# A change to a kernel

A Trainium2 kernel in raw Bass. Each change is traced through the code before it is run; then its result is given, and at the end why.

## The inputs

From the reference program:

~~~python
D_MODEL = 2048
BATCH = 1
SEQ = 128
DEPTH = 2
DEC_BATCH = 1
DEC_SEQ = 128
PAST_LEN = 128
GRID_W = 64
HEAD_DIM = 128
CONV_CH = 512
CONV_WIDTH = 31
GLOB_HEADS = 6
GLOB_KV = 2
WIN_HEADS = 6
WIN_KV = 2
WINDOW = 128
Q_BLOCK = 128
D_FF = 4 * D_MODEL
ROPE_THETA = 10000.0
NORM_EPS = 1e-6
NEG_INF = -1e30
GLOB_Q = GLOB_HEADS * HEAD_DIM
GLOB_KVW = GLOB_KV * HEAD_DIM
WIN_Q = WIN_HEADS * HEAD_DIM
WIN_KVW = WIN_KV * HEAD_DIM
MIX_WIDTH = CONV_CH + GLOB_Q + WIN_Q
IN_WIDTH = 2 * CONV_CH + GLOB_Q + 2 * GLOB_KVW + WIN_Q + 2 * WIN_KVW
IN_SPLITS = tuple(int(v) for v in np.cumsum(
    [2 * CONV_CH, GLOB_Q, GLOB_KVW, GLOB_KVW, WIN_Q, WIN_KVW])[:])
kernel_name = 'hybrid_dit_conv_gqa_swa_step'
_drawn_inputs = setup_inputs
def setup_inputs(seed: int = 0) -> dict:
    key = jax.random.key(seed)
    ks = jax.random.split(key, 32)
    f32 = jnp.float32
    n = lambda i, shape, s: jax.random.normal(ks[i], shape, f32) * s
    cache_g = (DEC_BATCH, DEPTH, PAST_LEN, GLOB_KV, HEAD_DIM)
    cache_w = (DEC_BATCH, DEPTH, PAST_LEN, WIN_KV, HEAD_DIM)
    return {
        'x_prompt': n(0, (BATCH, SEQ, D_MODEL), 1.0),
        'x_sample': n(1, (DEC_BATCH, DEC_SEQ, D_MODEL), 1.0),
        'cache_glob_k': n(2, cache_g, 1.0),
        'cache_glob_v': n(3, cache_g, 1.0),
        'cache_win_k': n(4, cache_w, 1.0),
        'cache_win_v': n(5, cache_w, 1.0),
        'c': n(6, (DEC_BATCH, D_MODEL), 1.0),
        'c_ctx': n(7, (D_MODEL,), 1.0),
        'w_ada': n(8, (DEPTH, D_MODEL, 6 * D_MODEL), 0.5 * D_MODEL ** -0.5),
        'b_ada': n(9, (DEPTH, 6 * D_MODEL), 0.02),
        'g_attn': 1.0 + n(10, (DEPTH, D_MODEL), 0.02),
        'g_mlp': 1.0 + n(11, (DEPTH, D_MODEL), 0.02),
        'w_in': n(12, (DEPTH, D_MODEL, IN_WIDTH), D_MODEL ** -0.5),
        'conv_w': n(13, (DEPTH, CONV_WIDTH, CONV_CH), CONV_WIDTH ** -0.5),
        'conv_b': n(14, (DEPTH, CONV_CH), 0.02),
        'conv_ln_g': 1.0 + n(15, (DEPTH, CONV_CH), 0.02),
        'conv_ln_b': n(16, (DEPTH, CONV_CH), 0.02),
        'q_norm_g': 1.0 + n(17, (DEPTH, HEAD_DIM), 0.02),
        'k_norm_g': 1.0 + n(18, (DEPTH, HEAD_DIM), 0.02),
        'sink': n(19, (DEPTH, WIN_HEADS), 0.5),
        'w_out': n(20, (DEPTH, MIX_WIDTH, D_MODEL), MIX_WIDTH ** -0.5),
        'w_mlp1': n(21, (DEPTH, D_MODEL, D_FF), D_MODEL ** -0.5),
        'w_mlp2': n(22, (DEPTH, D_FF, D_MODEL), D_FF ** -0.5),
        'g_final': 1.0 + n(23, (D_MODEL,), 0.02),
    }
def setup_inputs(seed=0):
    import zlib
    import numpy as np
    out = dict(_drawn_inputs(seed))
    spreads = {}
    factors = {'cache_glob_k': 3.886,
     'cache_glob_v': 3.067,
     'cache_win_k': 3.541,
     'cache_win_v': 2.909,
     'g_attn': 2.922,
     'g_mlp': 4.827,
     'conv_b': 8.0,
     'conv_ln_g': 30.106,
     'conv_ln_b': 29.945,
     'q_norm_g': 23.333,
     'k_norm_g': 2.83,
     'sink': 64.0,
     'g_final': 22.8}
    for name, (base, spread) in spreads.items():
        noise = np.random.default_rng([zlib.crc32(name.encode()), seed]).standard_normal(out[name].shape)
        drawn = base * np.exp(spread * noise) if base else spread * noise
        out[name] = __import__('jax').numpy.asarray(drawn.astype(out[name].dtype))
    for name, factor in factors.items():
        out[name] = (out[name] * factor).astype(out[name].dtype)
    return out
~~~

## The kernel

This version passes the check below. Parts that the changes do not touch are left out, as marked.

~~~python
import numpy as np
import concourse.bass as bass
from concourse import mybir
f32 = mybir.dt.float32
f32r = mybir.dt.float32r
ALU = mybir.AluOpType
ACT = mybir.ActivationFunctionType
AX = mybir.AxisListType
P = 128
S = 2
D = 2048
KT = D // P
TOK = S * P
DEPTH = 2
# ... lines 15 to 20 left out
HEADS = 6
KV = 2
GROUP = HEADS // KV
DFF = 4 * D
CHUNKS = DFF // D
SCALE = float(P) ** -0.5
IN, OUT, UP, DOWN = 7, 4, 4, 4
PAIRS_LAYER = IN + OUT + CHUNKS * (UP + DOWN)
PAIRS = DEPTH * PAIRS_LAYER
BANKS = 6 * D // 512
VECTORS = 6
MIX_STEPS = 1 + 2 * HEADS
ACT2_LAYER = MIX_STEPS + KT * CHUNKS
RES_LAYER = KT * (1 + CHUNKS)
UNROLL_K = 4
IN_COLS = ((0, 512), (256, 768), (1792, 1024), (1280, 1536), (2048, 3072), (2304, 2560), (2816, 3328))
CONV_TILES = ((0, 4), (2, 6))
KG, QG, VG, KW, VW = 0, 2, 8, 10, 6
ZQ_TILES = {2: (KG, QG), 3: (QG + 2, QG + 4), 4: (VG, KW), 5: (8, 2), 6: (4, VW)}
WIN_Q = (8, 9, 2, 3, 4, 5)
# ... lines 41 to 49 stand in the diff
QUARTERS = 4
OPEN_HALVES = 5
OPEN_STEPS = 4 * OPEN_HALVES
OPEN_UNITS = 2
QUARTER_EVENTS = QUARTERS - 2
UNITS_FIRST = {18: 2, 22: 3, 26: 3, 30: 3, 34: 3, 38: 3, 42: 3, 46: 3, 50: 3, 52: 1, 54: 3}
UNITS_SECOND = {6: 2, 14: 3, 18: 3, 26: 3, 30: 3, 36: 2, 38: 3, 42: 2, 46: 3, 50: 3, 54: 3}
# ... lines 57 to 69 left out
PRE_SLOTS = 8
# ... lines 71 to 81 left out
def build(nc, t):
    at = [DMA_SCRATCH + 256]
    def place(name, shape, dt, offset=None):
        size = 4 * int(np.prod(shape[1:]))
        if offset is None:
# ... lines 87 to 92 stand in the diff
    hs = place("hs", [P, KT, 2 * TOK], f32r)
    act2_at = at[0]
    act2 = place("act2", [P, KT, 2 * TOK], f32r)
    raw = place("raw", [P, 4, 8, 256], f32)
    hi = place("hi", [P, 4, 4, 256], f32r)
    lo = place("lo", [P, 4, 4, 256], f32r)
    ada = place("ada", [P, 2, D], f32)
    zq_at = at[0]
# ... lines 101 to 103 left out
    tmp = place("tmp", [P, 2, TOK], f32)
    tsum_at = at[0]
    tsum = place("tsum", [P, 2, TOK], f32)
    thid_at = at[0]
    thid = place("thid", [P, 2, TOK], f32)
    rows = place("rows", [P, 512], f32)
# ... lines 110 to 124 stand in the diff
    sinks = place("sinks", [P, DEPTH, HEADS], f32)
    nsinks = place("nsinks", [P, DEPTH, HEADS], f32)
    scalars = place("scalars", [P, 4], f32)
    eps, eps_sum, warm = scalars[:, 0:1], scalars[:, 1:2], scalars[:, 2:3]
    kq_std = place("kq_std", [P, 2 * KV + 2 * HEADS], f32)
    mx = place("mx", [P, 2 * HEADS, S], f32)
    nb = place("nb", [P, 2 * HEADS, S], f32)
    rsum = place("rsum", [P, 2 * HEADS, S], f32)
    esink = place("esink", [P, 2 * HEADS, S], f32)
    rinv = place("rinv", [P, 2 * HEADS, S], f32)
    assert at[0] <= 229368, at[0]
    xtok = place("xtok", [P, S, D], f32, hs_at)
    tok_ssq = ssq[:, 0:S]
# ... lines 138 to 142 left out
    pre = [pre_a[:, n] for n in range(4)] + [pre_q[:, n] for n in range(2)] + [ada[:, n] for n in range(2)]
    vrows = place("vrows", [P, DEPTH, 3, P], f32, zq_at + 16384)
    ring_q = place("ring_q", [P, 2, D], f32, zq_at)
    ring = [ada[:, 0], ada[:, 1], ring_q[:, 0], ring_q[:, 1], thin[:, :]]
# ... lines 147 to 152 stand in the diff
    rot = place("rot", [P, 2, TOK], f32, act2_at + 4096)
    std = place("std", [P, TOK], f32, act2_at + 6144)
    rstd = place("rstd", [P, TOK], f32, act2_at + 7168)
# ... lines 156 to 161 left out
    psum = nc.alloc_psum_tensor("bank", [P, 8, 512], f32)
    pb = [psum[:, n, :] for n in range(8)]
# ... lines 164 to 180 left out
    folded, pick_set = sem("folded"), sem("pick_set")
    hi_ready = sem("hi_ready")
    lo_ready = sem("lo_ready")
    half_used = sem("half_used")
# ... lines 185 to 196 left out
    ada_used, rows_ready = sem("ada_used"), sem("rows_ready")
    modps_ready, mods_done = sem("modps_ready"), sem("mods_done")
# ... lines 199 to 209 left out
    turn_ready, turn_drained = sem("turn_ready"), sem("turn_drained")
# ... lines 211 to 218 left out
    def walk(eng, layer, pair, stage, mixers):
        n = layer * PAIRS_LAYER
        a = layer * BANKS
        first, final = layer == 0, layer == DEPTH - 1
        stage("norm1", 0)
        mixers(layer)
        n += IN
        for i in range(1, OUT):
            pair("out", n + i, i, -1, a + 16 + i if first else None, False)
        stage("norm2", 0)
        n += OUT
        for c in range(CHUNKS):
            m = n + (UP + DOWN) * c
            for i in range(UP):
                pair("up", m + i, i, c, a + 20 + i if c == 0 else None, False)
            closing = c == CHUNKS - 1
            if closing:
                stage("clear", c)
            for i in range(DOWN):
                pair("down", m + UP + i, i, c, None, final and closing and i == DOWN - 1)
    def mixer_vector(layer):
        return layer * VECTORS + (2 if layer == 0 else 3)
    def units_behind(l, step):
        plan = UNITS_SECOND if l else UNITS_FIRST
        done = 2 if l else OPEN_UNITS
        done += sum(plan[x] for x in plan if x < step)
        return [done + u for u in range(plan.get(step, 0))]
    def event(v):
        return v + QUARTER_EVENTS
    def chunk_place(n, o):
        if 8 * n + o < OPEN_STEPS:
            q, c = divmod(o, OPEN_HALVES)
            return ((2 * q + (c - 1) // 2) % 3, (c - 1) % 2) if c else (3, q % 2)
        if isinstance(n, int) and (n + o // 8) % PAIRS_LAYER == IN:
# ... lines 253 to 259 left out
    def chunk_loads(n, o):
        if 8 * n + o < OPEN_STEPS:
            q, c = divmod(o, OPEN_HALVES)
            return (2 * q + (c - 1) // 2) // 3 + 1 if c else q // 2 + 1
        return n + o // 8 + 1
    def unit_slot(v, k):
        if v == THIN_VECTOR:
            return (1, 4)[k % 2]
        if v in WIDE_VECTORS:
            return (k + 2 * (v == WIDE_VECTORS[0])) % 4
        return (0, 1, 4)[k % 3]
    def units_of(v):
        return S if v in FOLDED else KT
    def used_before(v):
        return sum(units_of(w) for w in range(v))
    def slot_uses(v, k):
        return [(w, j) for w in range(PRE_JOBS // 4, v + 1) if w not in FOLDED for j in range(KT if w < v else k)
                if unit_slot(w, j) == unit_slot(v, k)]
    def slot_freed(v, k):
# ... lines 279 to 281 left out
        return used_before(w) + j + 1
    def units_landed(v, k):
        return len(slot_uses(v, k)) + 1
# ... lines 285 to 296 stand in the diff
        return next((v for units in last for v, k in units if k == units_of(v) - 1), None)
    def vectors_done(layer, vector):
        return event(layer * VECTORS + in_order(layer, vector // KT) + 1)
    def in_order(layer, vector):
        return FIRST_ORDER[vector] if layer == 0 else vector
    def q_rstd(h):
        return kq_std[:, 2 * KV + 2 * h:2 * KV + 2 * h + 2]
    def out_columns(e, m):
        first = e % 2 * TOK if e >= HEADS else 0
        return pb[5][:, first:first + m * TOK].rearrange("p (m q) -> p m q", m=m)
# ... lines 307 to 312 stand in the diff
    def ssq_base(layer, c):
        return norm_before(layer, c) * (KT - 1)
    def squared_tiles(layer, c):
        return norm_before(layer, c) * (KT - 1)
    def sums_left_out(layer, kind):
        return 2 * (2 * layer + (kind in ("up", "down"))) + 2 * OPEN_HALVES
    def squares_kept(kind, c):
        return kind == "out" or c == CHUNKS - 1
    def closes_norm(kind, i, c, g):
        return g == 1 and squares_kept(kind, c) and i == (OUT if kind == "out" else DOWN) - 1 and kind != "up"
    def follows_norm(kind, i, c):
        return kind == "up" and i == 0 and c == 0
# ... lines 325 to 328 left out
    with block:
        @block.sync
        def _(sp):
# ... lines 332 to 338 left out
            w_pre = t["w_ada"][0].rearrange("(p k) (m n) -> p k m n", k=KT, m=VECTORS)
            for u in range(4 * PRE_JOBS):
                q, kk = divmod(u, 8)
                after(sp, ada_used, u - PRE_SLOTS + 1)
                unit = pre[u % PRE_SLOTS].rearrange("p (k m n) -> p k m n", k=2, m=2)
                for m in range(2):
                    sp.dma_start(unit[:, :, m, :], w_pre[:, 2 * kk:2 * kk + 2, m, 512 * q:512 * q + 512])\
                      .then_inc(pre_landed[u % PRE_SLOTS], 16)
                for j in OPEN_LOADS.get(u, ()):
# ... lines 348 to 354 left out
            for l in range(DEPTH):
                w_of = {"out": t["w_out"][l], "up": t["w_mlp1"][l], "down": t["w_mlp2"][l]}
                def load(s, src):
                    sp.dma_start(raw[:, s, :, :], src.rearrange("(k p) n -> p k n", p=P)).then_inc(raw_landed[s], 16)
                def load_mixers(l):
                    n = l * PAIRS_LAYER
                    for p in range(OPEN_HALVES // 2 if l == 0 else 0, IN):
                        for s in range(4):
# ... lines 363 to 365 left out
                            load(s, t["w_in"][l][(s % 2) * (D // 2):(s % 2 + 1) * (D // 2),
                                                 IN_COLS[p][s // 2]:IN_COLS[p][s // 2] + 256])
                    for s in (0, 2, 1, 3):
                        sp.wait_ge(lo_ready, 8 * (n + IN) + 2 * s - 6)
                        load(s, t["w_out"][l][(s % 2) * (D // 2):(s % 2 + 1) * (D // 2),
                                              (s // 2) * 256:(s // 2 + 1) * 256])
                def load_pair(kind, n, i, c, a, last, w_of=w_of):
                    first_col = (i + UP * c if kind == "up" else i) * 512
                    first_row = c * D if kind == "down" else 0
                    for s in range(4):
                        after(sp, lo_ready, 8 * n - 8 + (3, 7, 4, 8)[s] if kind == "out" and i == 1
                              else 8 * n + 2 * s - 6)
                        load(s, w_of[kind][bass.ds(first_row + (s % 2) * (D // 2), D // 2),
# ... lines 379 to 387 left out
            sp.wait_ge(kv_stored, DEPTH * 4 * 16)
        @block.gpsimd
        def _(pool):
            def vector(l, v):
                src = t["w_ada"][l].rearrange("(p k) n -> p k n", k=KT)
                m = in_order(l, v % VECTORS)
                for k in range(KT):
                    slot = unit_slot(v, k)
                    if slot in (2, 3) and k < 4:
                        pool.wait_ge(half_used, 8 * (l * PAIRS_LAYER + IN + 1))
                    else:
                        pool.wait_ge(ada_used, slot_freed(v, k))
                    pool.dma_start(ring[slot], src[:, k, m * D:(m + 1) * D]).then_inc(ada_landed[slot], 16)
            def thin_load(k):
                slot = unit_slot(THIN_VECTOR, k)
                pool.wait_ge(ada_used, slot_freed(THIN_VECTOR, k))
                pool.dma_start(ring[slot], w_ada(THIN_VECTOR)[:, k, :]).then_inc(ada_landed[slot], 16)
            def fold_load(load):
                n, at_half = divmod(load, FOLD_LOADS)
# ... lines 407 to 412 stand in the diff
                    .then_inc(fold_landed[h], 16)
            def w_ada(v):
                l, m = divmod(v, VECTORS)
                m = in_order(l, m)
                return t["w_ada"][l].rearrange("(p k) n -> p k n", k=KT)[:, :, m * D:(m + 1) * D]
            for l in range(DEPTH):
# ... lines 419 to 431 left out
            pool.dma_start(sinks[:, :, :].rearrange("p l h -> p (l h)"),
                         t["sink"].rearrange("l h -> (l h)").partition_broadcast(P)).then_inc(sinks_in, 16)
            for v in range(PRE_JOBS // 4, THIN_VECTOR):
                vector(v // VECTORS, v)
            for load in range(2):
                fold_load(load)
            for k in range(2):
                thin_load(k)
            for c in range(CHUNKS):
# ... lines 441 to 454 stand in the diff
                pe.wait_ge(ssq_steps, ssq_base(l, c) + 1 + KT - 2)
                for s in range(S):
                    pe.matmul(pb[7][:, s:s + 1], ssq[:, s * P:(s + 1) * P], ones[:, 0:1], start=(s == 0), stop=False)
                for j in range(2):
# ... lines 459 to 462 left out
                    for s in range(S):
                        mm = pe.matmul(pb[7][:, s:s + 1], thid[:, j, s * P:(s + 1) * P], ones[:, 0:1],
# ... lines 465 to 475 left out
            def ada_unit(l, m, k):
                if k == 0:
                    pe.wait_ge(mods_done, event(l * VECTORS + m))
                v = l * VECTORS + m
                if v in FOLDED:
# ... lines 481 to 484 left out
            def ada_products(k, unit):
                for q in range(4):
                    mm = pe.matmul(ada_ps[32 * q:32 * q + 32, :], cT[:, k, :], unit[:, q * 512:(q + 1) * 512],
                                   start=(k == 0), stop=(k == KT - 1))
                mm.then_inc(ada_used, 1)
            def fold_sum(v, s):
                pe.wait_ge(pick_set, 1 + S)
                pe.wait_ge(folded, FOLD_STEPS * (FOLDED.index(v) + 1))
# ... lines 493 to 495 left out
                mm.then_inc(ada_used, 1)
            def quarter_unit(u):
                q, kk = divmod(u, 8)
                if kk == 0:
                    after(pe, mods_done, q)
# ... lines 501 to 505 left out
                mm.then_inc(ada_used, 1)
# ... lines 507 to 512 left out
            def open_chunk(o):
                q, c = divmod(o, OPEN_HALVES)
# ... lines 515 to 527 left out
                mm.then_inc(half_used, 1)
            def ada_turn(v):
                pe.wait_ge(rows_ready, event(v + 1))
# ... lines 531 to 546 left out
            pe.wait_ge(vecs_in, 16 * 10 * DEPTH)
# ... lines 548 to 553 left out
            pe.wait_ge(vecs_ready, DEPTH)
# ... lines 555 to 568 left out
            for l in range(DEPTH):
                def pair(kind, n, i, c, a, last, l=l):
                    acts = act2 if kind in ("out", "down") else hs
                    for g in range(2):
                        fresh = g == 0 and follows_norm(kind, i, c)
                        after(pe, bank_freed, 4 * n + 2 * g - 2 - sums_left_out(l, kind))
                        for h in range(4):
# ... lines 576 to 595 left out
                            mm.then_inc(half_used, 1)
# ... lines 597 to 636 left out
                def mixers(l):
                    n = l * PAIRS_LAYER
                    for step in range(OPEN_STEPS if l == 0 else 0, 8 * IN):
# ... lines 640 to 651 left out
                        mm.then_inc(half_used, 1)
# ... lines 653 to 657 left out
                    for pos in range(8):
# ... lines 659 to 668 left out
                        mm.then_inc(half_used, 1)
# ... lines 670 to 681 left out
                def unit(l, u):
                    v = mixer_vector(l) + u // KT
                    ada_unit(v // VECTORS, v % VECTORS, u % KT)
# ... lines 685 to 740 left out
                def sums(col, tiles):
                    for c, tile in enumerate(tiles):
                        for s in range(S):
                            mm = pe.matmul(kq_sums[:, col + 2 * c + s:col + 2 * c + s + 1], tile[:, s * P:(s + 1) * P],
                                           ones[:, 0:1], start=True, stop=True)
# ... lines 746 to 767 left out
                def values(l, e):
# ... lines 769 to 776 left out
                    elif e in (2, 5, 8, 10):
# ... lines 778 to 782 left out
                              start=False, stop=True).then_inc(out_ready, 1)
                def stage(name, c, l=l):
                    if name == "norm2" or name == "norm1" and l:
# ... lines 786 to 795 stand in the diff
            pe.wait_ge(bank_freed, 4 * PAIRS - sums_left_out(DEPTH, "in"))
            pe.wait_ge(xg_ready, KT)
            for s in range(S):
                final_turn(3, s, pb[s])
        @block.scalar
        def _(act):
            def split_hi(n, o):
                s, sub = chunk_place(n, o)
                act.wait_ge(raw_landed[s], 16 * chunk_loads(n, o))
                after(act, half_used, 8 * n + o - 3)
                act.activation(hi[:, o % 4, :, :], raw_chunk(n, o, s, sub), ACT.Copy).then_inc(hi_ready, 1)
            def ada_rows(v):
                act.wait_ge(ada_used, used_before(v + 1))
                after(act, modps_ready, event(v))
                act.activation(rows[:, :], ada_ps[:, :], ACT.Copy).then_inc(rows_ready, 1)
            act.wait_ge(c_in, 32)
            act.activation(csig[:, :, :], craw[:, :, :], ACT.Sigmoid).then_inc(c_sig, 1)
# ... lines 813 to 818 left out
            for l in range(DEPTH):
# ... lines 820 to 829 left out
            def open_values(g):
                act.wait_ge(half_used, OPEN_STEPS - 3 + g)
                act.activation(zc[:, 2 * g:2 * g + 2, :], pb[g][:, :].rearrange("p (c q) -> p c q", c=2),
                               ACT.Copy).then_inc(conv_copied, 1)
            def open_sigmoid(g):
                act.wait_ge(half_used, OPEN_STEPS - 1 + g)
                act.activation(zc[:, CT + 2 * g:CT + 2 * g + 2, :], pb[2 + g][:, :].rearrange("p (c q) -> p c q", c=2),
                               ACT.Sigmoid).then_inc(gate_sig, 1)
            def open_keys():
                act.wait_ge(half_used, OPEN_STEPS - 4)
                act.activation(zq[:, KG:KG + 2, :], pb[5][:, :].rearrange("p (c q) -> p c q", c=2),
                               ACT.Copy).then_inc(keys_copied, 1)
            for q in range(QUARTERS):
                act.wait_ge(ada_used, 8 * q + 8)
                after(act, modps_ready, q)
                act.activation(rows[:, :], ada_ps[:, :], ACT.Copy).then_inc(rows_ready, 1)
                act.wait_ge(mods_done, q + 1)
# ... lines 847 to 856 left out
            for l in range(DEPTH):
                def pair(kind, n, i, c, a, last, l=l):
                    for g in range(2):
                        for o in range(4 * g + 3, 4 * g + 7):
# ... lines 861 to 864 left out
                            elif closes_norm(kind, i, c, 1):
# ... lines 866 to 868 left out
                        if g == 1 and closed is not None:
                            ada_rows(closed)
                        if not closes_norm(kind, i, c, g):
                            act.wait_ge(half_used, 8 * n + 4 * g + 4)
# ... lines 873 to 884 left out
                def scaled(kind, l, c, k):
                    act.wait_ge(amul_ready, 2 * l + (kind == "down") + 1)
                    act.wait_ge(x_updated, 2 * (res_tiles(l, c) + k) + 2)
                    for s in range(S):
                        act.activation(xg[:, k, s * P:(s + 1) * P], xT[:, k, s * P:(s + 1) * P], ACT.Copy,
                                       scale=amul[:, k, s:s + 1]).then_inc(u_ready, 1)
                def copies(kind, n, g, l=l):
                    after(act, bank_freed, 4 * n + 2 * g - sums_left_out(l, kind))
                    act.activation(tmp[:, :, :], psum[:, 2 * g:2 * g + 2, TOK:2 * TOK], ACT.Copy).then_inc(tmp_ready, 2)
# ... lines 894 to 907 left out
                def mixers(l):
                    n = l * PAIRS_LAYER
                    for step in range(OPEN_STEPS if l == 0 else 0, 8 * (IN + 1)):
# ... lines 911 to 915 left out
                        if step % 4 == 3 and p < IN:
                            act.wait_ge(half_used, 8 * n + step + 1)
                            copies("in", n + p, g)
                    n += IN
                    for g in range(2):
                        act.wait_ge(half_used, 8 * n + 7 + g)
# ... lines 922 to 1077 left out
                def norm(q, shift, l=l):
# ... lines 1079 to 1081 left out
                    act.wait_ge(mods_done, vectors_done(l, shift))
# ... lines 1083 to 1092 left out
            act.wait_ge(stat_ready, 2 * DEPTH)
            act.activation(tok_std[:, :], pb[7][:, 0:S], ACT.Sqrt, bias=eps[:, :], scale=1.0 / D).then_inc(std_ready, 1)
            act.wait_ge(out_drained, 6)
            act.wait_ge(tok_rstd_ready, 2 * DEPTH + 1)
# ... lines 1097 to 1103 left out
        def _(dve):
# ... lines 1105 to 1109 left out
            def add_bias(l, m):
                dve.wait_ge(modps_ready, event(l * VECTORS + m + 1))
                tiles = bass.ds(KT * in_order(l, m), KT)
                dve.tensor_tensor(mods[:, l, tiles, :].rearrange("p (q t) s -> p q t s", q=4),
                                  mod_ps[:, 0:32].rearrange("p (t q s) -> p q t s", t=4, q=4),
                                  vecs[:, l, 0, tiles].rearrange("p (q t) -> p q t", q=4).unsqueeze(3)
                                  .to_broadcast([P, 4, 4, S]), ALU.add).then_inc(mods_done, 1)
            own = Steps(dve, dve_step)
            dve.memset(cT[:, :, :], 0.0).then_inc(c_ready, 1)
            dve.memset(ones[:, :], 1.0).then_inc(ones_set, 1)
# ... lines 1120 to 1135 left out
            dve.wait_ge(vecs_ready, DEPTH)
            def gains(l, scale, gain, first, m):
                return dve.scalar_tensor_tensor(
                    amul[:, first:first + m, :], mods[:, l, scale + first:scale + first + m, :], 1.0,
                    vecs[:, l, 0, gain + first:gain + first + m].unsqueeze(2).to_broadcast([P, m, S]), ALU.add, ALU.mult)
            def norm_tiles(q, shift, l, first, m):
                for step in range(first, first + m + 2):
# ... lines 1143 to 1151 left out
                    elif step < first + m:
                        for s in range(S):
                            dve.scalar_tensor_tensor(
                                ybuf[:, 2 * (step % UNROLL_K) + s, :], xT[:, step, s * P:(s + 1) * P],
                                amul[:, step, s:s + 1], rstd_cols[s],
                                ALU.mult, ALU.mult).then_inc(norm_y, 1)
                    k = step - 2
                    if k >= first:
                        for s in range(S):
                            dve.wait_ge(norm_hi, q * NORM_STEPS + S * k + s + 1)
                            dve.scalar_tensor_tensor(
                                hs[:, k, TOK + s * P:TOK + (s + 1) * P], ybuf[:, 2 * (k % UNROLL_K) + s, :],
                                mods[:, l, shift + k, s:s + 1], hs[:, k, s * P:(s + 1) * P].bitcast(f32),
                                ALU.add, ALU.subtract).then_inc(hs_ready, 1)
            def first_tap(l, first):
                for ch in (first, first + 1):
                    dve.tensor_scalar(yconv[:, ch, :].rearrange("p (s q) -> p s q", s=S),
                                      hpad[:, ch, :, 0:P], vecs[:, l, 1, ch:ch + 1],
                                      vecs[:, l, 1, V_CONVB + ch:V_CONVB + ch + 1], ALU.mult, ALU.add)\
# ... lines 1171 to 1185 left out
            for q in range(QUARTERS):
# ... lines 1187 to 1189 left out
                dve.tensor_tensor(tiles(mods[:, 0, 0:2 * KT, :]),
                                  mod_ps[:, 0:16].rearrange("p (t m s) -> p m t s", t=4, m=2),
                                  tiles(vecs[:, 0, 0, 0:2 * KT].unsqueeze(2)).to_broadcast([P, 2, 4, S]), ALU.add)\
                   .then_inc(mods_done, 1)
                dve.wait_ge(mods_done, q + 1)
                own.link(gains(0, SCALE1, V_GATTN, 4 * q, 4))
                norm_tiles(0, SHIFT1, 0, 4 * q, 4)
                for o in range(OPEN_HALVES * q + (q > 0), OPEN_HALVES * (q + 1) + (1 if q < QUARTERS - 1 else 2)):
                    split_lo(0, o)
                    if o == OPEN_STEPS:
                        dve.wait_ge(ada_used, 4 * PRE_JOBS)
# ... lines 1201 to 1208 left out
            for l in range(DEPTH):
                def pair(kind, n, i, c, a, last, l=l):
                    if closes_norm(kind, i, c, 1) and not last:
                        of, scale, gain = (l, SCALE2, V_GMLP) if kind == "out" else (l + 1, SCALE1, V_GATTN)
                        dve.wait_ge(mods_done, vectors_done(of, scale))
                        gains(of, scale, gain, 0, KT).then_inc(amul_ready, 1)
                    for g in range(2):
# ... lines 1216 to 1223 stand in the diff
                        first = 4 * i + 2 * g
                        if closes_norm(kind, i, c, g):
                            for j in range(2):
                                if j == 0:
                                    dve.wait_ge(first_closed, 2 * l + (kind == "down") + 1)
                                else:
# ... lines 1230 to 1237 stand in the diff
                            dve.wait_ge(hid_hi, up_tiles(l, c) + first + 2)
# ... lines 1239 to 1244 stand in the diff
                            for j in range(2 if squares_kept(kind, c) else 0):
                                square_sum(c, i, g, j)
                        if last:
# ... lines 1248 to 1250 left out
                    if closed is not None:
                        add_bias(*divmod(closed, VECTORS))
                def fold_step(load, s):
                    n, at_half = divmod(load, FOLD_LOADS)
                    k, h = divmod(at_half, 2)
                    cols = slice(h * (D // 2), (h + 1) * (D // 2))
                    if s == 0:
# ... lines 1258 to 1263 stand in the diff
                    else:
# ... lines 1265 to 1274 stand in the diff
                    dve.wait_ge(x_updated, 2 * (res_tiles(DEPTH - 1, CHUNKS - 1) + k) + 2)
                    dve.tensor_scalar(xg[:, k, :], xT[:, k, :], vecs[:, 0, 2, V_GF + k:V_GF + k + 1], None, ALU.mult)\
                       .then_inc(xg_ready, 1)
                def residual(kind, i, g, j, total, l=l):
                    gate = GATE1 if kind == "out" else GATE2
                    tile = bass.ds(4 * i + 2 * g + j, 1)
                    for s in range(S):
                        x = xT[:, tile, s * P:(s + 1) * P]
                        dve.scalar_tensor_tensor(x, total[:, :, s * P:(s + 1) * P],
                                                 mods[:, l, bass.ds(gate + 4 * i + 2 * g + j, 1), s], x,
                                                 ALU.mult, ALU.add).then_inc(x_updated, 1)
# ... lines 1286 to 1290 left out
                def square_sum(c, i, g, j, l=l):
                    dve.wait_ge(sq_ready, squared_tiles(l, c) + 4 * i + 2 * g + j + 1)
                    dve.wait_ge(ssq_steps, ssq_base(l, c) + 4 * i + 2 * g + j + 1)
                    dve.tensor_tensor(ssq[:, :], ssq[:, :], thid[:, j, :], ALU.add).then_inc(ssq_steps, 1)
                def mixers(l):
                    n = l * PAIRS_LAYER
                    for step in range(OPEN_STEPS if l == 0 else 0, 8 * (IN + 1)):
# ... lines 1298 to 1305 left out
                        if step % 4 == 3 and p < IN:
# ... lines 1307 to 1309 left out
                            elif p >= 5:
                                dve.wait_ge(score_ready, 2 * HEADS * l + (2 if p == 5 else 4 + 2 * g))
                            dve.wait_ge(tmp_ready, 4 * (n + p) + 2 * g + 2 - sums_left_out(l, "in"))
                            dve.tensor_tensor(z[:, first:first + 2, :], psum[:, 2 * g:2 * g + 2, 0:TOK], tmp[:, :, :],
                                              ALU.add).then_inc(bank_freed, 2)
# ... lines 1315 to 1321 stand in the diff
                            square_sum(-1, 0, g, j)
                def mix_ops(l, step):
                    if l and step == 8:
# ... lines 1325 to 1328 left out
                    for first, plan in enumerate(TAP_PLAN[l]):
                        for tap in plan.get(step, ()):
# ... lines 1331 to 1343 left out
                    if step == VECTOR_STEP[l] + 2:
                        add_bias(*divmod(mixer_vector(l), VECTORS))
                    if step == 34:
                        invert(3, 2 * KV + 4, 8)
                    if step == 46:
                        dve.wait_ge(conv_tap, TAP_OPS * (l + 1))
                        dve.wait_ge(kq_summed, 3 * (l + 1))
                        dve.tensor_tensor(ysq[:, 0:2, :], yconv[:, 0:2, :], yconv[:, 2:4, :], ALU.add)\
                           .then_inc(conv_folded, 1)
                    if step == 50:
                        dve.wait_ge(conv_act, 5 * l + 2)
                        dve.tensor_tensor(ysq[:, 0:2, :], ysq[:, 0:2, :], ysq[:, 2:4, :], ALU.add).then_inc(conv_folded, 1)
                    if step == 48:
                        dve.wait_ge(conv_act, 5 * l + 1)
                        dve.tensor_tensor(yconv[:, :, :], yconv[:, :, :],
                                          nmean[:, :].unsqueeze(1).to_broadcast([P, CT, TOK]), ALU.add)\
# ... lines 1360 to 1365 left out
                    if step == 54:
                        own.wait(own.n)
                        for ch in range(CT):
                            dve.tensor_scalar(yconv[:, ch, :], yconv[:, ch, :],
                                              vecs[:, l, 2, V_LNG + ch:V_LNG + ch + 1],
                                              vecs[:, l, 2, V_LNB + ch:V_LNB + ch + 1], ALU.mult, ALU.add)\
# ... lines 1372 to 1375 left out
                    if step == 57:
                        add_bias(*divmod(mixer_vector(l) + 1, VECTORS))
# ... lines 1378 to 1389 left out
                def conv_tap_ops(l, tap, first):
                    for ch in (first, first + 1):
                        dve.wait_ge(conv_tap, TAP_OPS * l + TAP_COUNT[l][tap - 1, ch])
                        y = yconv[:, ch, :].rearrange("p (s q) -> p s q", s=S)
                        dve.scalar_tensor_tensor(y, hpad[:, ch, :, tap:tap + P],
                                                 vecs[:, l, 1, 4 * tap + ch:4 * tap + ch + 1], y,
                                                 ALU.mult, ALU.add).then_inc(conv_tap, 1)
                def rope(l, r, z):
# ... lines 1398 to 1404 left out
                    dve.tensor_tensor(x, x, rt, ALU.add).then_inc(rope_done, 1)
# ... lines 1406 to 1431 left out
                def norm(q, shift, l=l):
                    dve.wait_ge(std_ready, q + 1)
                    dve.reciprocal(tok_rstd[:, :], tok_std[:, :]).then_inc(tok_rstd_ready, 1)
                    split_lo(*((l * PAIRS_LAYER + IN + OUT, 3) if shift == SHIFT2 else (l * PAIRS_LAYER, 3)))
                    dve.wait_ge(mods_done, vectors_done(l, shift))
                    norm_tiles(q, shift, l, 0, KT)
                def stage(name, c, l=l):
                    if name == "norm1" and l:
                        norm(2 * l, SHIFT1)
                    elif name == "norm2":
                        norm(2 * l + 1, SHIFT2)
                    elif name == "clear":
                        dve.memset(ssq[:, :], 0.0).then_inc(ssq_steps, 1)
                walk(dve, l, pair, stage, mixers)
            dve.wait_ge(std_ready, 2 * DEPTH + 1)
            dve.reciprocal(tok_rstd[:, :], tok_std[:, :]).then_inc(tok_rstd_ready, 1)
            dve.wait_ge(out_drained, 6)
            dve.wait_ge(tok_rstd_ready, 2 * DEPTH + 1)
# ... lines 1450 to 1452 left out
def mix_steps(layer, step):
    if layer or step >= 8 * IN:
        return [step]
    return [v for v in range(OPEN_STEPS - 4, 8 * IN)
            if OPEN_STEPS + (v - OPEN_STEPS + 4) * (8 * IN - OPEN_STEPS) // (8 * IN - OPEN_STEPS + 4) == step]
# ... lines 1458 to 1469 left out
def tap_plan(layer):
    plan = [{}, {}]
    a, b = iter(range(1, TAPS)), iter(range(1, TAPS))
    if layer == 0:
        gates = ((0, 0), (0, 2))
        for step in range(16, 46):
            plan[0][step] = [next(a)]
            plan[1][step] = [next(b)]
    else:
        gates = ((9, 0), (17, 2))
        for step in range(10, 18):
            plan[0][step] = [next(a), next(a)]
        for step in range(18, 32):
            plan[0][step] = [next(a)]
        for step in range(18, 46):
            plan[1][step] = [next(b), next(b)] if step in (33, 34) else [next(b)]
    count, n = {}, 0
    for step in range(48):
        for at_step, first in gates:
# ... lines 1489 to 1492 left out
        for first in range(2):
            for tap in plan[first].get(step, ()):
# ... lines 1495 to 1497 left out
    assert n == TAP_OPS and next(a, None) is None and next(b, None) is None
    return plan, count
def half_of(kind, i, g):
    return 2 * UP * (kind == "down") + 2 * i + g
def fold_plan():
    plan, first = {}, 0
    for c in range(CHUNKS):
        for kind in ("up", "down"):
            for half in range(2 * UP):
                i, g = divmod(half, 2)
                loads = 1 + (kind == "down" and c < CHUNKS - 1 and g == 0)
                if kind == "up" and (c == 0 or c == 2 and half < 2):
                    loads = 2 * g * (c == 2)
# ... lines 1511 to 1522 stand in the diff
def mix_tile(e):
    return CT + e
def exps_before(l, e):
    return 5 * HEADS * l + 2 * min(e, HEADS) + 3 * max(0, e - HEADS)
def up_tiles(l, c):
    return KT * (CHUNKS * l + c)
# ... lines 1529 to 1548 left out
_OUTS = [("y_prompt", (1, P, D)), ("y_sample", (1, P, D))] + [
    (name, (1, DEPTH, P, KV, P)) for name in ("new_glob_k", "new_glob_v", "new_win_k", "new_win_v")]
# ... lines 1551 to 1567 left out
~~~

## The check

Each version is built for the chip and then run in the instruction-level simulator with its race detector on. The run must end, and the outputs must be finite and agree with the reference within bounds. A version can fail by a data race, a semaphore race, a deadlock, NaN or inf, wrong values, a read of memory that it has not written, or a refusal by the build. The simulator fills memory that was never written with NaN and refuses most reads of bytes that still belong to an earlier tile. The race detector takes semaphore waits and drains, with what follows from them, as order. Queue order serves between TensorE's matmuls and transposes, except in the row-tile case below; on another engine it does not order a compute instruction's write after an earlier compute instruction's read, whatever the distance. It also counts as data races, when nothing orders them, two engines on one PSUM bank and 32-partition quadrant, reads included; two matmuls from different row tiles of one tiling mode into one bank and quadrant; and two Pool instructions in which different Q7 cores both read or both write the same 16 partitions, the cores being counted from each operand's start partition. A wait on an engine's compute instruction covers its earlier compute instructions. Most reads of SBUF or PSUM bytes last written under another tensor's name are refused, padding included.

## Change 1, to the kernel above

~~~diff
--- before.py
+++ after.py
@@ -41,9 +41,11 @@
 OUT_CHUNKS = (1, 0, 2, 3)
 HALVES = 2 * IN
 FIRST_ORDER = (0, 1, 2, 4, 3, 5)
-WIDE_VECTORS = (5, 11)
+WIDE_VECTORS = (5,)
 THIN_VECTOR = 6
-FOLDED = (7, 8)
+FOLDED = (7, 8, 11)
+LATE_GATE = FOLDED[-1]
+LATE_LAYER = LATE_GATE // VECTORS
 FOLD_LOADS = 2 * KT
 FOLD_STEPS = FOLD_LOADS * S
 DMA_SCRATCH = 8192
@@ -87,6 +89,10 @@
             offset = at[0]
             at[0] += (size + 31) // 32 * 32
         return nc.alloc_sbuf_tensor_at(name, list(shape), dt, offset=offset)
+    csig = place("csig", [P, S, KT], f32)
+    amul = place("amul", [P, KT, S], f32)
+    ssq = place("ssq", [P, TOK], f32)
+    ones = place("ones", [P, P], f32)
     thin = place("thin", [P, D], f32)
     xT = place("xT", [P, KT, TOK], f32)
     hs_at = at[0]
@@ -110,15 +116,11 @@
     mods = place("mods", [P, DEPTH, 96, S], f32)
     vecs = place("vecs", [P, DEPTH, 3, P], f32)
     cst = place("cst", [P, CONSTS], f32)
-    ones = place("ones", [P, P], f32)
-    ssq = place("ssq", [P, TOK], f32)
     tok_std = place("tok_std", [P, S], f32)
     tok_rstd = place("tok_rstd", [P, S], f32)
     cT = place("cT", [P, KT, 32], f32)
     craw_at = at[0]
     craw = place("craw", [P, S, KT], f32)
-    csig = place("csig", [P, S, KT], f32)
-    amul = place("amul", [P, KT, S], f32)
     kcT = place("kcT", [P, 2 * KV, P], f32)
     ybuf_at = at[0]
     ybuf = place("ybuf", [P, 2 * UNROLL_K, P], f32)
@@ -147,6 +149,7 @@
     fold_in = ada[:, 0].rearrange("p (h n) -> p h n", h=2)
     fold = ring_q
     pick = place("pick", [P, S, 32], f32, craw_at)
+    late = [buf.rearrange("p (m q) -> p m q", m=KT // 2) for buf in (thin[:, :], ada[:, 1])]
     zc = place("zc", [P, 2 * CT, TOK], f32, act2_at)
     qsq = place("qsq", [P, 4, TOK], f32, act2_at)
     ysq = place("ysq", [P, CT, TOK], f32, act2_at)
@@ -285,12 +288,12 @@
     def units_inside(l, kind, i, a, c, g):
         if a is not None and kind == "out":
             return [(a // 4, 4 * (a % 4) + 2 * g + u) for u in range(2)]
-        if a is not None and g == 1:
+        if a is not None and g == 1 and l == 0:
             return [(a // 4, 4 * i + u) for u in range(2 if follows_norm(kind, i, c) else 0, 4)]
         if l == 0 and c == 1:
             return [(THIN_VECTOR, half_of(kind, i, g) - 1 + u) for u in range(2 * g)]
-        if l == 0 and (c, kind, i, g) in FOLD_SUMS:
-            return [(FOLD_SUMS[c, kind, i, g], s) for s in range(S)]
+        if (l, c, kind, i, g) in FOLD_SUMS:
+            return [(FOLD_SUMS[l, c, kind, i, g], s) for s in range(S)]
         return []
     def vector_closed(l, kind, i, a, c):
         last = [units_inside(l, kind, i, a, c, g) for g in range(2)]
@@ -307,6 +310,8 @@
     def hidden_base(layer, c):
         return layer * ACT2_LAYER + MIX_STEPS + KT * c
     def res_tiles(layer, c):
+        if layer == LATE_LAYER and c >= 0:
+            return layer * RES_LAYER + 2 * KT
         return layer * RES_LAYER + KT * (c + 1)
     def norm_before(layer, c):
         return 2 * layer + (c >= 0)
@@ -407,6 +412,8 @@
                 k, h = divmod(at_half, 2)
                 if load < 2:
                     pool.wait_ge(ada_used, used_before(THIN_VECTOR))
+                elif at_half < 2 and FOLDED[n] == LATE_GATE:
+                    pool.wait_ge(ada_used, used_before(LATE_GATE))
                 else:
                     pool.wait_ge(folded, S * (load - 1))
                 pool.dma_start(fold_in[:, h, :], w_ada(FOLDED[n])[:, k, h * (D // 2):(h + 1) * (D // 2)])\
@@ -441,14 +448,16 @@
                 for kind in ("up", "down"):
                     for i in range(UP):
                         for g in range(2):
-                            for load in FOLD_AT.get((c, kind, i, g), ()):
-                                if load + 2 < FOLD_LOADS * len(FOLDED):
+                            for load in FOLD_AT.get((0, c, kind, i, g), ()):
+                                if load + 2 < FOLD_LOADS * (len(FOLDED) - 1):
                                     fold_load(load + 2)
                             for u in range(2 if c == 1 and g == 1 and half_of(kind, i, g) + 1 < KT else 0):
                                 thin_load(half_of(kind, i, g) + 1 + u)
-            pool.wait_ge(folded, FOLD_STEPS * len(FOLDED))
-            for v in range(FOLDED[-1] + 1, DEPTH * VECTORS):
+            pool.wait_ge(folded, FOLD_STEPS * (len(FOLDED) - 1))
+            for v in range(FOLDED[-2] + 1, LATE_GATE):
                 vector(v // VECTORS, v)
+            for load in range(FOLD_LOADS * (len(FOLDED) - 1), FOLD_LOADS * len(FOLDED)):
+                fold_load(load)
         @block.tensor
         def _(pe):
             def norm_sums(l, c):
@@ -786,10 +795,10 @@
                         norm_sums(*((l, -1) if name == "norm2" else (l - 1, CHUNKS - 1)))
                         spread_rstd(2 * l + (name == "norm2"))
                         for u in range(2):
-                            if name == "norm2":
+                            if name == "norm1":
+                                unit(l, u)
+                            elif l != LATE_LAYER:
                                 ada_unit(l, 5, u)
-                            else:
-                                unit(l, u)
                 walk(pe, l, pair, stage, mixers)
             pe.wait_ge(out_drained, 6)
             norm_sums(DEPTH - 1, CHUNKS - 1)
@@ -1216,8 +1225,8 @@
                         for o in range(4 * g + 3, 4 * g + 7):
                             if not (last and o >= 8 or o == 3 and follows_norm(kind, i, c)):
                                 split_lo(n, o)
-                            if l == 0 and (o - 4 * g - 3) // S < len(FOLD_AT.get((c, kind, i, g), ())):
-                                fold_step(FOLD_AT[c, kind, i, g][(o - 4 * g - 3) // S], (o - 4 * g - 3) % S)
+                            if (o - 4 * g - 3) // S < len(FOLD_AT.get((l, c, kind, i, g), ())):
+                                fold_step(FOLD_AT[l, c, kind, i, g][(o - 4 * g - 3) // S], (o - 4 * g - 3) % S)
                             if last and o < 7:
                                 for k in range(3 * (o - 3), 3 * (o - 2)):
                                     times_gain(k)
@@ -1230,8 +1239,11 @@
                                     dve.wait_ge(half_used, 8 * n + 8)
                                 residual(kind, i, g, j, pb[2 * g + j][:, 0:TOK].rearrange("p (m q) -> p m q", m=1))
                             closing_square(c, i)
+                        elif gate_late(kind, c) and c == 0:
+                            dve.wait_ge(ada_used, used_before(LATE_GATE))
+                            both_summed(kind, n, g, late_tiles(first))
                         else:
-                            both_summed(kind, n, g)
+                            both_summed(kind, n, g, tsum[:, :, :])
                         if kind == "up":
                             dve.scalar_tensor_tensor(thid[:, :, :], tsum[:, :, :], 0.0, tsum[:, :, :],
                                                      ALU.max, ALU.mult).then_inc(relu2_ready, 2)
@@ -1239,6 +1251,13 @@
                             dve.tensor_tensor(act2[:, first:first + 2, TOK:2 * TOK], thid[:, :, :],
                                               act2[:, first:first + 2, 0:TOK].bitcast(f32), ALU.subtract)\
                                .then_inc(act2_ready, 2)
+                            if l == LATE_LAYER and c == CHUNKS - 1:
+                                dve.wait_ge(mods_done, event(LATE_GATE + 1))
+                                for j in range(2):
+                                    residual("down", i, g, j, late_tiles(first)[:, j:j + 1, :])
+                        elif gate_late(kind, c):
+                            if c:
+                                dve.tensor_tensor(late_tiles(first), late_tiles(first), tsum[:, :, :], ALU.add)
                         elif not closes_norm(kind, i, c, g):
                             for j in range(2):
                                 residual(kind, i, g, j, tsum[:, j:j + 1, :])
@@ -1258,6 +1277,8 @@
                         dve.wait_ge(fold_landed[h], 16 * (load // 2 + 1))
                     if at_half == 0:
                         dve.wait_ge(ada_used, used_before(FOLDED[n] if n else THIN_VECTOR))
+                        if FOLDED[n] == LATE_GATE:
+                            dve.wait_ge(half_used, 8 * (PAIRS_LAYER + IN + 1))
                     if k == 0:
                         dve.tensor_scalar(fold[:, s, cols], fold_in[:, h, :], cT[:, k, s:s + 1], None, ALU.mult)\
                            .then_inc(folded, 1)
@@ -1265,10 +1286,14 @@
                         dve.wait_ge(folded, S * (load - 2) + s + 1)
                         dve.scalar_tensor_tensor(fold[:, s, cols], fold_in[:, h, :], cT[:, k, s:s + 1],
                                                  fold[:, s, cols], ALU.mult, ALU.add).then_inc(folded, 1)
-                def both_summed(kind, n, g, l=l):
+                def gate_late(kind, c, l=l):
+                    return kind == "down" and l == LATE_LAYER and c < CHUNKS - 1
+                def late_tiles(first):
+                    return late[first // (KT // 2)][:, first % (KT // 2):first % (KT // 2) + 2, :]
+                def both_summed(kind, n, g, out, l=l):
                     done = 4 * n + 2 * g + 2 - sums_left_out(l, kind)
                     dve.wait_ge(tmp_ready, done)
-                    dve.tensor_tensor(tsum[:, :, :], psum[:, 2 * g:2 * g + 2, 0:TOK], tmp[:, :, :], ALU.add)\
+                    dve.tensor_tensor(out, psum[:, 2 * g:2 * g + 2, 0:TOK], tmp[:, :, :], ALU.add)\
                        .then_inc(bank_freed, 2)
                     dve.wait_ge(bank_freed, done)
                 def times_gain(k):
@@ -1315,7 +1340,7 @@
                     n += IN
                     dve.memset(ssq[:, :], 0.0).then_inc(ssq_steps, 1)
                     for g in range(2):
-                        both_summed("out", n, g)
+                        both_summed("out", n, g, tsum[:, :, :])
                         for j in range(2):
                             residual("out", 0, g, j, tsum[:, j:j + 1, :])
                         for j in range(2):
@@ -1511,12 +1536,17 @@
                 if kind == "down" and c == CHUNKS - 1 and i > 1:
                     loads = 0
                 if loads:
-                    plan[c, kind, i, g] = range(first, first + loads)
+                    plan[0, c, kind, i, g] = range(first, first + loads)
                 first += loads
+    assert first == FOLD_LOADS * (len(FOLDED) - 1)
+    for half in range(2, 2 + FOLD_LOADS):
+        c, at = divmod(half, 2 * (UP + DOWN))
+        plan[DEPTH - 1, c, ("up", "down")[at // (2 * UP)], at % (2 * UP) // 2, at % 2] = range(first, first + 1)
+        first += 1
     assert first == FOLD_LOADS * len(FOLDED)
     return plan
 FOLD_AT = fold_plan()
-FOLD_SUMS = {(2, "up", 0, 0): FOLDED[0], (3, "down", 2, 0): FOLDED[1]}
+FOLD_SUMS = {(0, 2, "up", 0, 0): FOLDED[0], (0, 3, "down", 2, 0): FOLDED[1], (1, 2, "up", 1, 0): LATE_GATE}
 HEAD_GROUPS = (0, 1, 2, 3, 4, 5, 6, 8, 10)
 TAP_PLAN, TAP_COUNT = zip(*(tap_plan(layer) for layer in range(DEPTH)))
 ROPES = ((26, KG), (28, QG), (30, QG + 2), (34, QG + 4), (42, KW), (46, WIN_Q[0]), (49, WIN_Q[2]), (53, WIN_Q[4]))
~~~

### Trace

1. The diff in order.
   - Constants: `WIDE_VECTORS` loses 11 and `FOLDED` gains it. `LATE_GATE` = 11, `LATE_LAYER` = 1.
   - Placement: `csig`, `amul`, `ssq`, `ones` move to the front. They leave the regions after `cst` and after `craw`.
   - `late`: views of `thin` and `ada[:, 1]` as [P, 8, 256].
   - `units_inside`: the up units become layer 0 only, and `FOLD_SUMS` gains a layer key.
   - `res_tiles`: a fixed base for layer 1.
   - Pool: fold loads 64..95 after vectors 9 and 10.
   - PE `stage`: vector 5 units only for layer 0.
   - DVE: late sums, late residuals, and a fold guard on `half_used`.
   - `fold_plan`: 32 loads in layer 1, and a third sum.

2. Fold plan counts. For layer 0 the loads are c=0: 0+12, c=1: 8+12, c=2: (0+2+6)+12, c=3: 8+4, total 64. `assert first == FOLD_LOADS * (len(FOLDED) - 1)` holds at 64.
   For layer 1, halves 2..33 take loads 64..95. Half 2 is (0, up, 1, 0), half 17 is (1, up, 0, 1), half 33 is (2, up, 0, 1). The end is 96 = 32*3.
   The sum at (1, 2, "up", 1, 0) is the half after the last load. `fold_sum` waits `folded` >= 64*3 = 192, which is 96 loads times two steps. The counts agree.

3. Is there a deadlock in the Pool and DVE chain? Pool issues loads 2..63 in layer 0, waits `folded` >= 128, and runs vectors 9 and 10. Then loads 64 and 65 wait `ada_used` >= `used_before(11)` = 9 vectors before 11 less two folded... the count needs care: vectors 0..10 are eleven, two of them folded, so 9*16+2*2 = 148.
   Those units run in layer 1's norm1 and mixers, before (0, up, 1, 0). Load 66 waits `folded` >= 130, met by the steps of load 64. Load 95 waits 188, met by the steps of load 93.
   `fold_landed[0]` for load 64 needs 16*33, the 33rd even load. No cycle appears.

4. Do the fold buffers clash? `fold_in` is `ada[:, 0]`, ring slot 0, used by vectors 9 and 10; the wait for 148 frees it.
   `fold` is `ring_q`, over `zq`. The new `dve.wait_ge(half_used, 8 * (PAIRS_LAYER + IN + 1))` puts the first writes after the first out pair of layer 1. That is the same guard that Pool's `vector` uses for slots 2 and 3. The later accumulations wait `S * (load - 2) + s + 1`. Closed.

5. Late sums. For down c=0, DVE waits `ada_used` >= 148 before writing `thin` and `ada[:, 1]`, slots 4 and 1, so PE has finished with them. `first` = 0, 2, .., 14 gives buffer `first // 8` and rows `first % 8` and the next, in range.
   For c=1 and c=2 the add into `late` carries no increment. Can the next `both_summed` overwrite `tsum` under its read? The next half first runs `split_lo(n, 4*g+3)`. PE needs that chunk to complete the half, ACT waits `half_used` at `8 * n + 4 * g + 4` before its copy, and `both_summed` waits `tmp_ready`. A wait on the later split covers the earlier add, so `tsum` is ordered, and so is the next chunk's read of `late`.

6. Late residuals. In up c=3, `mods_done` must reach `event(12)` = 14. Sum (11, 1) closes vector 11 in up c=2, i=1; ACT's `ada_rows` waits `used_before(12)` = 150, and `add_bias` follows at that pair's end on DVE. Up c=3 is later, so the wait can be met.
   The 16 tiles are covered by i=0..3, g=0..1, j=0..1. With out, the tiles before down c=3 are 32, matching `layer * RES_LAYER + 2 * KT`. Closed.

7. PE `stage`: norm1 with layer 1 keeps `unit(l, u)`. Norm2 of layer 0 keeps `ada_unit(0, 5, u)`. Layer 1 drops its two units and the twelve others fall away through `l == 0` in `units_inside`. `unit_slot` for vector 5 still adds 2. Closed.

8. Placement. Who depends on the old neighbours? `pick = place("pick", [P, S, 32], f32, craw_at)` is unchanged. Its size per partition is 4*2*32 = 256 bytes. `craw` [P, 2, 16] takes 4*32 = 128 bytes.
   Before, `csig` took the next 128 bytes, so `pick` covered exactly `craw` and `csig`, both spent once c is formed. After, the order is `craw`, then `kcT`, then `ybuf`. `place` rounds to 32 bytes and 128 needs no rounding, so `kcT` starts at `craw_at + 128`. Bytes 128..255 of `pick`, which are `pick[:, 1, :]`, now are `kcT[:, 0, 0:32]`.

9. Is `kcT` alive at the same time? It is [P, 2*KV, P], four tiles: two global and two window key heads of 128 past keys. It has no `DEPTH` axis, while `cache_glob_k` and `cache_win_k` carry a depth of 2. So each layer's transposed keys have to be written there before that layer's scores. Its writing lines are left out; the shape and name give this reading.
   `pick` is set once: `pe.wait_ge(pick_set, 1 + S)` uses a constant 3 for every sum, with no layer term. The first sum, of vector 7 in layer 0's (2, up, 0, 0), already needs it, so it is set before layer 1's mixers.

10. Following the bytes: `pick` is written before layer 0's c=2. Layer 1's mixers then write `kcT[:, 0, 0:32]` over the `s` = 1 half. At (1, 2, up, 1, 0) `fold_sum(11, 1)` reads `pick[:, 1, :]`, last written as `kcT`. If `pick` is set in the opening ahead of layer 0's keys, the same refusal comes at `fold_sum(7, 1)`. If instead it is set after those keys are written, layer 0's scores could read `pick` bytes as `kcT`.
    Each order ends in a read under the wrong name. Whether the two writes also lack an order cannot be told, since the lines that set both are left out.

11. The remaining moves: `ones`, `ssq` and `amul` keep names and sizes, and no printed view uses their old offsets. The total space changes by nothing.

12. Weighing: the scheduling of the late gate closes at every printed wait. The certain fault is the placement: `pick` still spans 256 bytes from `craw_at`, but only 128 of them are spent storage, and the rest are live `kcT`. A read of bytes belonging to another tensor is forecast. A race between the writers of `pick` and `kcT` is the second possibility, and wrong values the third.

Verdict before the run: it reads memory that it has not written, or goes out of bounds (chance of passing: 10 in 100).

### Result

The version failed with a data race.

~~~text
RaceCondition: Single-core race (core 0)
WRITE(kcT_75) without proper synchronization with prior op WRITE(pick_94) which is DVE instruction #114, but this WRITE is only synchronized with DVE instructions through #113.
Prior Instruction I-19640 : DVE Memset out=[dt.float32@pick_94_set:[[64, 128], [1, 64]]] mode=Const constant=0  update:S[pick_set]++1
Current Instruction I-15732 : ACT Activation wait:S[turn_ready]>=1 out=[dt.float32@kcT_75_set:[[512, 128], [1, 512]]] in=[dt.float32@bank_set+3584:[[4096, 128], [1, 512]], 0, 1, 0] func=ActivationFunctionType.Copy  update:S[turn_drained]++1
~~~

## Trying a fix

Steps 8 to 10 found this: the memset of `pick_94` spans 64 words from `craw_at`, and the ACT write of `kcT_75`, behind only `turn_ready` >= 1, covers the last 32. The move of `csig` set it off; the repair must put 128 spent bytes after `craw`, which `csig` supplies.

~~~diff
--- before.py
+++ after.py
@@ -90,5 +90,4 @@
             at[0] += (size + 31) // 32 * 32
         return nc.alloc_sbuf_tensor_at(name, list(shape), dt, offset=offset)
-    csig = place("csig", [P, S, KT], f32)
     amul = place("amul", [P, KT, S], f32)
     ssq = place("ssq", [P, TOK], f32)
@@ -122,4 +121,5 @@
     craw_at = at[0]
     craw = place("craw", [P, S, KT], f32)
+    csig = place("csig", [P, S, KT], f32)
     kcT = place("kcT", [P, 2 * KV, P], f32)
     ybuf_at = at[0]
~~~

`pick` again covers exactly the 128 bytes of `craw` and the 128 of `csig`, as in the passing kernel, so neither its memset nor `fold_sum` meets `kcT`. The space total stays the same, and named offsets move with their buffers. The remaining risk is a fault that the early stop hid: a left-out view that relied on the old place of `amul`, `ssq` or `ones`, or an unordered access in the late gate. The printed waits there close, so a pass is likelier. Chance of passing: 77 in 100.

The patched version passed the check.

The pass confirms that `csig` back after `craw` removes the overlap and that no fault was left behind it in the simulator; the patched version was not run on a chip. It cures the fault and adds no wait. It gives up one part of the change, the move of `csig` to the front. The try's "must put 128 spent bytes after `craw`" is too strict: 256 bytes elsewhere whose earlier contents are spent, and that nothing else writes until the last fold sum has read `pick`, would serve `pick`, for instance `craw_at` and `craw` moved to the front as well, directly before `csig`, if no left-out line relies on their old place.

## Why change 1 failed

The rule is the check's: only waits and drains, with what follows from them, order two engines' writes to the same bytes. The overlap is the code's. Before the change no such wait was needed here, because `csig` held the second half of `pick`'s span and `kcT` began after it.

A chip would likely be harmed: the Trainium skill's page "Trainium Architecture — The Big Picture" says that engines synchronise only through semaphores and unsynchronised access to the same memory is a real hazard. Whichever write is later, one tensor loses these bytes while both are likely still needed: the keys for the scores, `pick` for the fold sums.

The trace in hindsight. Steps 8 and 9 found the overlap, and step 10 the two writes. The false step is the ranking in 12, which rests on 10's "Each order ends in a read under the wrong name" and puts the race second. Step 10 left open whether the two writes have an order; step 12 took later reads as the first failure. The lines that set `pick` and `kcT` are not printed; the message shows them on DVE and on ACT. No printed line orders a key copy against `pick_set`; the only printed wait on it is PE's in `fold_sum`, whose first use is in layer 0's up c=2. Two writers of shared bytes without a printed ordering wait should have put a data race first.

Step 3 breaks off mid-sentence, but its 9*16+2*2 = 148 is right. Step 7 miscounts: besides the two units of the norm stage, fourteen fall away in layer 1, two in the first up pair and four in each of the next three, not twelve; nothing rests on it. Step 5's closing about `tsum` and `late` rests on a chain through unprinted waits; the patched version leaves those lines alone and passes. Step 9's reading, that `kcT` is rewritten for each layer, is likely and not shown by the message.

To carry over. When a placement is moved, recompute the byte span of every tensor placed at a fixed offset over its old neighbours. If the new neighbour is written by another engine, look for a wait between the two writes before forecasting a stale read.
